# A change to a kernel

A Trainium2 kernel in raw Bass. Each change is traced through the code before it is run; then its result is given, and at the end why.

## The inputs

From the reference program:

~~~python
D_MODEL = 1024
BATCH = 1
SEQ = 1024
DEPTH = 2
DEC_BATCH = 1
DEC_SEQ = 64
PAST_LEN = 2048
CHUNK = 64
N_EVEN = (DEPTH + 1) // 2
N_ODD = DEPTH // 2
HEAD_DIM = 64
Q_BLOCK = 128
LN_EPS = 1e-5
ALPHA = (2 * DEPTH) ** 0.25
BETA = (8 * DEPTH) ** -0.25
D_FF = 4 * D_MODEL
A_HEADS = 8
A_KV_HEADS = 2
A_GROUP = A_HEADS // A_KV_HEADS
WINDOW = 128
WIN_CHUNKS = WINDOW // CHUNK
B_HEADS = 8
B_WIDTH = B_HEADS * HEAD_DIM
W_LORA = 64
A_LORA = 64
G_LORA = 128
B_COLS = 3 * B_WIDTH + W_LORA + A_LORA + G_LORA
RWKV_GN_EPS = 64e-5
C_HEADS = 4
C_VDIM = 2 * HEAD_DIM
C_WIDTH = C_HEADS * C_VDIM
D_HEADS = 8
D_KV_HEADS = 2
D_GROUP = D_HEADS // D_KV_HEADS
IDX_HEADS = 8
IDX_DIM = 64
TOPK_MAX = 256
EVEN_SPLIT = [A_HEADS * HEAD_DIM, A_KV_HEADS * HEAD_DIM, A_KV_HEADS * HEAD_DIM, B_COLS]
COLS_E = sum(EVEN_SPLIT)
COLS_O = sum(ODD_SPLIT)
D_MIX_E = A_HEADS * HEAD_DIM + B_WIDTH
D_MIX_O = C_WIDTH + D_HEADS * HEAD_DIM
kernel_name = 'chunk_streaming_hybrid_encoder_step'
~~~

The reference program's inputs, by name, type and shape:

~~~text
x_prompt: float32 [1, 1024, 1024]
x_sample: float32 [1, 64, 1024]
cache_a_k: float32 [1, 1, 128, 2, 64]
cache_a_v: float32 [1, 1, 128, 2, 64]
state_b_shift: float32 [1, 1, 1, 1792]
state_b_wkv: float32 [1, 1, 8, 64, 64]
cache_c_k: float32 [1, 1, 2048, 4, 2, 64]
cache_c_v: float32 [1, 1, 2048, 4, 128]
cache_d_k: float32 [1, 1, 2048, 2, 64]
cache_d_v: float32 [1, 1, 2048, 2, 64]
cache_d_kidx: float32 [1, 1, 2048, 64]
w_in_even: float32 [1, 1024, 2560]
sink_a: float32 [1, 8]
mu_b: float32 [1, 1792]
w0_b: float32 [1, 512]
w_up_b: float32 [1, 64, 512]
a0_b: float32 [1, 512]
a_up_b: float32 [1, 64, 512]
g_up_b: float32 [1, 128, 512]
k_k_b: float32 [1, 512]
k_a_b: float32 [1, 512]
r_k_b: float32 [1, 8, 64]
lnx_g_b: float32 [1, 512]
lnx_b_b: float32 [1, 512]
w_out_even: float32 [1, 1024, 1024]
w_in_odd: float32 [1, 1024, 2888]
lam_q1_c: float32 [1, 64]
lam_k1_c: float32 [1, 64]
lam_q2_c: float32 [1, 64]
lam_k2_c: float32 [1, 64]
subln_g_c: float32 [1, 128]
w_out_odd: float32 [1, 1024, 1024]
ln_mix_g: float32 [2, 1024]
ln_mix_b: float32 [2, 1024]
ln_ffn_g: float32 [2, 1024]
ln_ffn_b: float32 [2, 1024]
w_ff_up: float32 [2, 1024, 4096]
w_ff_down: float32 [2, 4096, 1024]
~~~

## The kernel

This version passes the check below. Parts that the changes do not touch are left out, as marked.

~~~python
import math
import numpy as np
import concourse.bass as bass
from concourse import mybir
F32 = mybir.dt.float32
F32R = mybir.dt.float32r
F16 = mybir.dt.float16
BF16 = mybir.dt.bfloat16
ALU = mybir.AluOpType
ACT = mybir.ActivationFunctionType
AX = mybir.AxisListType
D = 1024
KD = D // 128
TP = 1024
TS = 64
TE = TP + TS
NB = 3
TB = -(-TE // (2 * NB)) * 2
T = NB * TB
# ... lines 20 to 43 left out
CONST = {}
# ... lines 45 to 49 left out
    CONST[_n] = (_at, _c)
    _at += _c
NCONST = _at
# ... lines 53 to 87 left out
class Steps:
    def __init__(self, nc, name, steps):
        self.sem, self.steps, self.at = nc.alloc_semaphore(name), list(steps), 0
# ... lines 91 to 98 left out
def ds(start, n):
    return bass.ds(start, n) if not isinstance(start, int) else slice(start, start + n)
# ... lines 101 to 111 left out
def bank(m, b):
    return m.ps[:, b * 512:(b + 1) * 512]
def linear_out(m, buf):
    return m.ps[:, buf * 2048:(buf + 1) * 2048].rearrange("p (b t) -> p b t", b=4)[:, 0:NB, 0:TB]
def heads4(ap):
    return ap.rearrange("p (h c) -> p h c", h=4)
SLOTS = 4
HIGHS = 2
RING = (SLOTS + HIGHS) * 1024
def rounded(m, ap):
    size, over = math.prod(ap.shape[1:]), (m.arena_at // 4 + ap.offset) % 8
    key = (ap.offset, size)
    if key not in m.rounded:
        m.rounded[key] = m.nc.alloc_sbuf_tensor_at(f"rounded_{ap.offset}_{size}", [128, over + size], F32R,
                                                   offset=m.arena_at + 4 * (ap.offset - over))
    whole = m.rounded[key][:, over:over + size]
    return whole if len(ap.shape) == 2 else whole.rearrange("p (k c) -> p k c", k=ap.shape[1])
class Ring:
    def __init__(self, m):
        nc, self.m = m.nc, m
        self.loaded = [nc.alloc_semaphore(f"weights_loaded{s}") for s in range(SLOTS)]
# ... lines 133 to 136 left out
        self.x_high, self.x_split = nc.alloc_semaphore("operand_high"), nc.alloc_semaphore("operand_split")
        self.next = (0, [0] * SLOTS, 0, 0)
    def begin(self, at, ndma, pieces, tiles):
        self.pieces, self.loads, self.operands, self.tiles = self.next
        self.ndma = ndma
        self.next = (self.pieces + pieces,
                     [n + len(range(s, pieces, SLOTS)) * ndma * 16 for s, n in enumerate(self.loads)],
                     self.operands + 8, self.tiles + tiles)
        arena = self.m.arena
        self.low = arena[:, at:at + SLOTS * 1024].rearrange("p (s k c) -> p s k c", s=SLOTS, k=8)
        self.high = arena[:, at + SLOTS * 1024:at + RING].rearrange("p (s k c) -> p s k c", s=HIGHS, k=8)
        return self
    def load(self, sp, at, u, first, pairs):
        if not first or u >= SLOTS:
            sp.wait_ge(self.used, at + (self.pieces + u + 1 - SLOTS))
        for dst, src in pairs(self.low[:, u % SLOTS]):
            sp.dma_start(dst, src).then_inc(self.loaded[u % SLOTS], 16)
    def split(self, dve, at, fills, u, first):
        nc, m = self.m.nc, self.m
        low, high = self.low[:, u % SLOTS], self.high[:, u % HIGHS]
        dve.wait_ge(self.loaded[u % SLOTS], fills * 16 * self.ndma + (self.loads[u % SLOTS] + (u // SLOTS + 1) * 16 * self.ndma))
        if not first or u >= HIGHS:
            dve.wait_ge(self.used, at + (self.pieces + u + 1 - HIGHS))
        nc.vector.tensor_copy(rounded(m, high), low).then_inc(self.weights_high, 1)
        dve.wait_ge(self.weights_high, at + (self.pieces + u + 1))
        nc.vector.tensor_tensor(rounded(m, low), low, rounded(m, high), ALU.subtract).then_inc(self.weights_split, 1)
    def multiply(self, pe, at, u, x_high, x_low, ready=None):
        nc, m = self.m.nc, self.m
        pe.wait_ge(self.weights_split, at + (self.pieces + u + 1))
        low, high = self.low[:, u % SLOTS], self.high[:, u % HIGHS]
# ... lines 167 to 177 left out
def linear(m, name, tiles, loads, ndma, parts, operand, evacuate, on_vector=False, then=None, norm=None):
# ... lines 179 to 181 left out
    ring = m.linears.begin(m.ring, ndma, tiles, tiles)
    high = m.high.rearrange("p (k t) -> p k t", k=8)
    with nc.Block() as block:
        @block.sync
        def _(sp):
            def fill(i, first):
                for u in range(per):
                    ring.load(sp, i * per, u, first, lambda slot: loads(i, u, slot))
            repeat(sp, parts, fill)
        @block.gpsimd
        def _(pool):
            if on_vector:
                for u in range(tiles):
                    sum_square(m, u)
        @block.tensor
        def _(pe):
            if norm:
                norm.tensor(pe)
            def multiply(i, first):
                for u in range(per):
                    if norm and first and u == 1:
                        norm.scales_read(pe)
                    if not first or u >= 2:
                        pe.wait_ge(ring.freed, i * per + (ring.tiles + u - 1))
                    ready = (lambda k: pe.wait_ge(ring.x_split, ring.operands + k + 1)) if first and u == 0 else None
                    ring.multiply(pe, i * per, u, lambda k: high[:, k, :], operand, ready)
            repeat(pe, [(0, 1), (1, rounds)], multiply)
        def leave(engine, i, u):
            engine.wait_ge(ring.used, i * per + (ring.pieces + u + 1))
            evacuate(engine, i * per + u, linear_out(m, u % 2)).then_inc(ring.freed, 1)
            if then:
                engine.wait_ge(ring.freed, i * per + (ring.tiles + u + 1))
                then(i * per + u)
        @block.scalar
        def _(act):
            if norm:
                norm.scalar(act, ring, high)
            else:
                for k in range(8):
                    nc.scalar.activation(rounded(m, high[:, k, :]), operand(k), ACT.Copy).then_inc(ring.x_high, 1)
            if on_vector:
                for u in range(tiles):
                    act.wait_ge(ring.freed, ring.tiles + u + 1)
                    square_tile(m, m.x[:, u, :], u)
            else:
                repeat(act, [(0, 1), (1, rounds)], lambda i, first: [leave(act, i, u) for u in range(per)])
        @block.vector
        def _(dve):
            if norm:
                norm.vector(dve, ring, high, lambda: ring.split(dve, 0, 0, 0, True))
            def body(i, first):
                for u in range(per):
                    if not (norm and first and u == 0):
                        ring.split(dve, i * per, i, u, first)
                    if first and u == 0 and not norm:
                        for k in range(8):
                            dve.wait_ge(ring.x_high, ring.operands + k + 1)
                            nc.vector.tensor_tensor(rounded(m, operand(k)), operand(k), rounded(m, high[:, k, :]),
                                                    ALU.subtract)\
                                .then_inc(ring.x_split, 1)
# ... lines 242 to 249 left out
def sum_tile(m, tile, u):
# ... lines 251 to 253 left out
    else:
        nc.vector.wait_ge(m.tile_summed, m.tiles_summed)
        nc.vector.tensor_tensor(m.sum, m.sum, tile, ALU.add).then_inc(m.tile_summed, 1)
# ... lines 257 to 262 left out
def sum_square(m, u):
# ... lines 264 to 267 left out
    else:
        nc.gpsimd.wait_ge(m.square_summed, m.squares + u)
        nc.gpsimd.tensor_tensor(m.square_sum, m.square_sum, m.squares_of[:, u % 2, :], ALU.add)\
            .then_inc(m.square_summed, 1)
def place_sums(m, tiles):
    m.squares += 8
    m.sum, m.square_sum, m.squares_of = tiles[:, 0, :], tiles[:, 1, :], tiles[:, 2:4, :]
def join(m, pool, joined):
    high = m.high.rearrange("p (k t) -> p k t", k=8)
    for k in range(8):
        m.nc.gpsimd.tensor_tensor(m.x[:, k, :], rounded(m, m.x[:, k, :]), rounded(m, high[:, k, :]), ALU.add)\
            .then_inc(joined, 1)
def weight_view(w):
    return w.rearrange("(k p) c -> p k c", p=128)
def halves(slot, src):
    return [(slot[:, 0:4], src[:, 0:4]), (slot[:, 4:8], src[:, 4:8])]
def grouped_columns(slot, w, base, a):
# ... lines 285 to 296 stand in the diff
    edge = m.arena[:, at + 2 * T:at + 2 * T + 28].rearrange("p (k e) -> p k e", e=2)
    lastc = m.arena[:, at + 2 * T + 28:at + 2 * T + 56]
    lastr = m.arena[:, at + 2 * T + 64:at + 2 * T + 192]
    assert at + 2 * T + 192 <= m.limit - 8 * T
    shifts = 14
# ... lines 302 to 318 stand in the diff
                    .then_inc(stored, 16)
            sp.wait_ge(stored, 32)
        @block.tensor
        def _(pe):
# ... lines 323 to 337 stand in the diff
                    .then_inc(ring.freed, 1)
        @block.vector
        def _(dve):
            def shift(j):
                x, d = p[:, EVEN_TILES[j], :], diff[:, j % 2]
                dve.wait_ge(ring.freed, ring.tiles + j + 1)
                nc.vector.tensor_copy(lastc[:, j:j + 1], x[:, TP - 1:TP])
                nc.vector.tensor_copy(lastc[:, 14 + j:15 + j], x[:, TE - 1:TE])
                nc.vector.tensor_scalar(edge[:, j, 0:1], x[:, 0:1], -1.0, None, ALU.mult)
                nc.vector.tensor_tensor(edge[:, j, 1:2], m.col(ROWS["shift"] + j), x[:, TP:TP + 1], ALU.subtract)\
                    .then_inc(*S.step(f"edge{j}"))
                nc.vector.tensor_tensor(d[:, 1:T], x[:, 0:T - 1], x[:, 1:T], ALU.subtract).then_inc(*S.step(f"diff{j}"))
                dve.wait_ge(S.sem, S.done(0, f"diff{j}"))
                nc.vector.tensor_copy(d[:, 0:T:TP], edge[:, j, :]).then_inc(*S.step(f"first{j}"))
                dve.wait_ge(S.sem, S.done(0, f"first{j}"))
# ... lines 353 to 364 stand in the diff
            nc.vector.tensor_copy(lastr[0:28, :], bank(m, 3)[0:28, 0:128]).then_inc(last_moved, 1)
def tile_of(p, tile):
    if isinstance(tile, int):
        return p[:, tile, :]
    return p[:, ds(tile, 1), :].rearrange("p a t -> p (a t)")
ODD_TILES = ([("idx", 2816, 17)] + [("ck", 512 + 128 * a, 4 + a) for a in range(4)] + [("dk", 2048, 16)]
# ... lines 371 to 373 left out
ODD_TURNED = [u for u, (name, _, _) in enumerate(ODD_TILES) if name in ("idx", "ck", "dk", "cv", "dv")]
def project_odd(m, norm):
    nc, io = m.nc, m.io
    w = weight_view(io["w_in_odd"][0])
    rest = m.arena[:, m.after_x + 18 * T:m.after_x + 18 * T + 9 * 640 + 72]
# ... lines 379 to 382 left out
    tiles = len(ODD_TILES)
    ring = m.linears.begin(m.ring, 2, tiles, tiles)
    high = m.high.rearrange("p (k t) -> p k t", k=8)
    norm.dest = p[:, 8:16, :]
    kept, values_stored = nc.alloc_semaphore("x1_kept"), nc.alloc_semaphore("values_stored")
    stored = [nc.alloc_semaphore(f"rows_stored{i}") for i in range(2)]
    turned, rows = nc.alloc_semaphore("rows_turned_pe"), nc.alloc_semaphore("rows_moved")
# ... lines 390 to 392 left out
    groups = [(0, 4), (4, 8), (8, 9)]
    staged = [p[:, 14 + i, 0:512].rearrange("p (t c) -> p t c", t=4) for i in range(2)]
    def loads(u, slot):
        name, at, _ = ODD_TILES[u]
        if name == "idx":
            return [(slot[:, :, 0:72], w[:, :, at:at + 72]), (slot[:, :, 72:128], w[:, :, 0:56])]
        if name == "dq":
            return grouped_columns(slot, w, 1536, at // 64)
        return halves(slot, w[:, :, at:at + 128])
# ... lines 402 to 409 left out
    with nc.Block() as block:
        @block.sync
        def _(sp):
# ... lines 413 to 434 left out
            for u in range(tiles):
                ring.load(sp, 0, u, True, lambda slot: loads(u, slot))
                if u == 3:
                    sp.wait_ge(ring.x_high, ring.operands + 8)
                    sp.dma_start(io["x_kept"], p[:, 8:16, :].rearrange("p k t -> p (k t)")).then_inc(kept, 16)
# ... lines 440 to 442 left out
                if v == keys[0]:
                    sp.wait_ge(turned, group_at(v, 2) + 1)
# ... lines 445 to 450 left out
            for i in range(2):
                sp.wait_ge(stored[i], 16 * len(keys) * len(groups) // 2)
            sp.wait_ge(values_stored, 16 * 4)
        @block.tensor
        def _(pe):
            norm.tensor(pe)
            def turn(u, g):
# ... lines 458 to 461 left out
                pe.wait_ge(ring.freed, ring.tiles + u + 1)
                wide = 72 if name == "idx" else 128
                a, z = groups[g]
                for t in range(a, z):
                    tokens = slice(t * 128, min(t * 128 + 128, TE))
                    last = nc.tensor.transpose(bank(m, 3 + 4 * (n % 2))[0:tokens.stop - tokens.start,
                                                                        (t - a) * 128:(t - a) * 128 + wide],
                                               p[0:wide, tile, tokens], m.c("ident")[0:wide, 0:wide])
                last.then_inc(turned, 1)
            for u in range(tiles):
                if u == 1:
                    norm.scales_read(pe)
                if u >= 2:
                    pe.wait_ge(ring.freed, ring.tiles + u - 1)
                def ready(k):
                    if u == 0:
                        pe.wait_ge(ring.x_split, ring.operands + k + 1)
# ... lines 479 to 482 left out
        def _(act):
# ... lines 484 to 486 left out
            for u in range(tiles):
                name, _, tile = ODD_TILES[u]
                if name == "cv" and tile == 8:
                    act.wait_ge(kept, 16)
                if name == "iq":
                    act.wait_ge(turned, group_at(ODD_TURNED[-1], 2) + 1)
                    for i in range(2):
                        act.wait_ge(stored[i], 16 * len(keys) * len(groups) // 2)
                act.wait_ge(ring.used, ring.pieces + u + 1)
                nc.scalar.activation(blocks(p[:, tile, :]), linear_out(m, u % 2), ACT.Copy).then_inc(ring.freed, 1)
# ... lines 497 to 542 left out
def project_out(m, name, w, mixed, grouped):
# ... lines 544 to 546 left out
    def loads(i, u, slot):
        cols = ds(i * 512 + 128 * u, 128)
        return [(slot[0:64, grouped:grouped + 4], by_group[0][:, :, cols]),
                (slot[64:128, grouped:grouped + 4], by_group[1][:, :, cols]),
                (slot[:, plain:plain + 4], rows[:, plain:plain + 4, cols])]
    place_sums(m, m.p[:, 8 + grouped:12 + grouped, :])
    linear(m, name, 8, loads, 3, [(0, 1), (1, 2)], mixed, add_residual(m), on_vector=True,
           then=lambda tile: sum_tile(m, m.x[:, tile, :], tile))
def mlp(m, layer, norm):
# ... lines 556 to 560 left out
    m.acc, high, hidden, hidden_high = (m.arena[:, w + n * 8 * T:w + (n + 1) * 8 * T]
                                        .rearrange("p (k t) -> p k t", k=8) for n in range(4))
    assert w + 32 * T + RING <= m.limit
    ring = m.linears.begin(w + 32 * T, 2, 64, 0)
# ... lines 565 to 569 left out
    with nc.Block() as block:
        @block.sync
        def _(sp):
            def fill(q, first):
                for u in range(8):
                    ring.load(sp, q * 16, u, first,
                              lambda slot: halves(slot, up[:, :, ds(q * D + 128 * u, 128)]))
                for u in range(8):
                    ring.load(sp, q * 16, 8 + u, first,
                              lambda slot: halves(slot, down[:, ds(q * 8, 8), 128 * u:128 * u + 128]))
            repeat(sp, quarters, fill)
        @block.gpsimd
        def _(pool):
            for u in range(8):
                sum_square(m, u)
        @block.tensor
        def _(pe):
            norm.tensor(pe)
            def multiply(q, first):
                for u in range(8):
# ... lines 590 to 595 left out
                    ready = (lambda k: pe.wait_ge(ring.x_split, ring.operands + k + 1)) if first and u == 0 else None
                    ring.multiply(pe, q * 16, u, lambda k: high[:, k, :], lambda k: m.x[:, k, :], ready)
                for u in range(8):
# ... lines 599 to 602 left out
                    ready = (lambda k: pe.wait_ge(hidden_split, q * 8 + (had + k + 1))) if u == 0 else None
# ... lines 604 to 620 left out
        def _(dve):
            def split_hidden(q, u):
                dve.wait_ge(squared, q * 8 + (had + u + 1))
                nc.vector.tensor_copy(rounded(m, hidden_high[:, u, :]), hidden[:, u, :]).then_inc(hidden_rounded, 1)
                dve.wait_ge(hidden_rounded, q * 8 + (had + u + 1))
                nc.vector.tensor_tensor(rounded(m, hidden[:, u, :]), hidden[:, u, :],
                                        rounded(m, hidden_high[:, u, :]),
                                        ALU.subtract).then_inc(hidden_split, 1)
            def add(q, u):
                dve.wait_ge(ring.used, q * 16 + (ring.pieces + 9 + u))
                acc = blocks(m.acc[:, u, :])
                if isinstance(q, int) and q == 0:
                    nc.vector.scalar_tensor_tensor(out=acc, in0=acc, scalar=ALPHA, in1=linear_out(m, u % 2),
                                                   op0=ALU.mult, op1=ALU.add).then_inc(added, 1)
                else:
                    nc.vector.tensor_tensor(acc, acc, linear_out(m, u % 2), ALU.add).then_inc(added, 1)
# ... lines 637 to 652 left out
class Norm:
    def __init__(self, m, name, gain, shift, source=None, split=True):
        nc = m.nc
        self.m, self.gain, self.shift, self.split = m, gain, shift, split
# ... lines 657 to 688 left out
    def scalar(self, act, ring=None, high=None):
# ... lines 690 to 696 left out
        for k in range(8):
# ... lines 698 to 700 left out
            if self.split:
                act.wait_ge(self.G.sem, self.G.done(0, f"g{k}"))
                nc.scalar.activation(rounded(m, high[:, k, :]), self.dest[:, k, :], ACT.Copy).then_inc(ring.x_high, 1)
    def vector(self, dve, ring=None, high=None, early=None):
# ... lines 705 to 712 left out
        def low(k):
            dve.wait_ge(ring.x_high, ring.operands + k + 1)
            tt(rounded(m, m.x[:, k, :]), self.dest[:, k, :], rounded(m, high[:, k, :]), ALU.subtract)\
                .then_inc(ring.x_split, 1)
# ... lines 717 to 720 left out
        tt(self.small[:, 1, :], self.sums[:, 1, 0:9], self.small[:, 0, :], ALU.subtract).then_inc(*self.V.step("var"))
# ... lines 722 to 728 left out
        nc.vector.scalar_tensor_tensor(out=self.diag, in0=m.c("ident").unsqueeze(1).to_broadcast([128, 9, 128]),
# ... lines 730 to 737 left out
        for k in range(8):
            normal(k)
            if self.split and k >= 2:
                low(k - 2)
# ... lines 742 to 769 stand in the diff
            n = 0
            for name, src, count in by_rows:
                act.dma_start(rows[ROWS[name]:ROWS[name] + count, :],
                              src[0].rearrange("(k p) -> k p", p=128)).then_inc(params, 16)
# ... lines 774 to 779 left out
                act.dma_start(rows[ROWS[name]:ROWS[name] + 16, :],
                              io[src].rearrange("l (k p) -> (l k) p", p=128)).then_inc(params, 16)
            act.dma_start(m.sink, io["sink_a"].partition_broadcast(128).rearrange("p a h -> p (a h)"))\
               .then_inc(sinks, 16)
# ... lines 784 to 811 stand in the diff
                    at = (t % 2) * 1024 + k * 128
                    last = nc.tensor.transpose(m.ps[:, at:at + n], natural[0:n, t, k * 128:(k + 1) * 128],
                                               m.c("ident")[0:n, 0:n])
                last.then_inc(turned, 1)
            pe.wait_ge(params, 16 * 14)
            nc.tensor.transpose(bank(m, 4)[:, 0:128], rows, m.c("ident")).then_inc(turned, 1)
def window_attention(m):
    nc, io = m.nc, m.io
    w = m.work
# ... lines 821 to 830 left out
    top, low, total, sink_e, inv = (st[:, 8 * n:8 * n + 8] for n in range(5))
# ... lines 832 to 836 left out
    with nc.Block() as block:
# ... lines 838 to 853 left out
        def _(pool):
            nc.gpsimd.memset(qz, 0.0)
            join(m, pool, m.joined)
        @block.tensor
        def _(pe):
            def turn(bk, src, n, name):
                nc.tensor.transpose(bank(m, bk)[0:n, 0:128], src, m.c("ident")).then_inc(*pre.step(name))
            for t in range(9):
                n = 128 if t < 8 else TS
                if t >= 4:
                    pe.wait_ge(prev.sem, prev.done(0, f"v{t - 4}"))
                turn(t % 4, vT[:, t * 128:t * 128 + n], n, f"v{t}")
            pe.wait_ge(cached, 32)
            turn(4, kcache, 128, "kc")
            turn(5, kT[:, TP - 128:TP], 128, "k7")
            turn(6, kT[:, TP:TE], TS, "k8")
        @block.vector
        def _(dve):
            for t in range(9):
                n = 128 if t < 8 else TS
                dve.wait_ge(pre.sem, pre.done(0, f"v{t}"))
                nc.vector.tensor_copy(vn[0:n, t, :], bank(m, t % 4)[0:n, 0:128]).then_inc(*prev.step(f"v{t}"))
            for name, bk, dst in (("kc", 4, kct), ("k7", 5, out_rows[:, 0, :]), ("k8", 6, out_rows[0:64, 1, :])):
                dve.wait_ge(pre.sem, pre.done(0, name))
                n = dst.shape[0]
                nc.vector.tensor_copy(dst, bank(m, bk)[0:n, 0:128]).then_inc(*prev.step(name))
    names = ("a_scores", "a_probs_turned", "a_out", "a_rows_turned", "a_q", "a_probs_moved", "a_rows_moved")
    PS, PT, PO, PU, AQ, AM, AU = (Steps(nc, n, [n]) for n in names)
    VP = Steps(nc, "a_logits", [f"logits{h}" for h in range(4)] + ["max", "top", "low"])
    VN = Steps(nc, "a_norm", ["sum", "inv", "norm"])
    AE = Steps(nc, "a_exps", [f"exp{h}" for h in range(4)] + ["sink"])
    kept = nc.alloc_semaphore("x_kept")
# ... lines 886 to 893 left out
    def tiles(t):
        return (1,) if kind(t) == "first" else (0, 1)
    def rows_of(t, j):
        return TS if kind(t) == "sample" and j == 1 else 128
    with nc.Block() as block:
        @block.sync
        def _(sp):
            sp.dma_start(io["x_kept"], m.arena[:, m.x_at:m.x_at + 8 * T]).then_inc(kept, 16)
            sp.wait_ge(kept, 16)
        def rounds(engine, body):
            body(0, 1)
            with engine.Fori(1, NQ - 1) as t:
                body(t, t + 1)
            body(NQ - 1, NQ)
            body(NQ, None)
# ... lines 909 to 911 left out
        def _(act):
            def take_wait(t, place):
                if not isinstance(t, int):
                    idle = m.om[:, 5 + place:6 + place]
                    nc.scalar.activation(idle, idle, ACT.Copy)
            def load(t, g):
                n = TS if kind(t) == "sample" else 128
                if waits(t):
                    ended(act, PS, t * 2 + (g - 2))
                take_wait(t, g)
                half = slice(64 * g, 64 * g + 64)
                nc.scalar.activation(qz[half, 4 * g:4 * g + 4, 0:n], q[half, :, ds(t * 128, n)], ACT.Copy,
                                     scale=SCALE).then_inc(*one(AQ))
            def exponentials(t, g):
                a, z = keys(t)
                act.wait_ge(VP.sem, VP.done(t * 2 + g, "low"))
# ... lines 928 to 971 left out
        def _(dve):
            def prepare(t, g):
# ... lines 974 to 989 left out
                nc.vector.tensor_scalar(low[:, mine], low[:, mine], -1.0, None, ALU.mult).then_inc(*VP.step("low"))
# ... lines 991 to 1077 left out
def rwkv_prepare(m):
    nc, io = m.nc, m.io
# ... lines 1080 to 1089 left out
    sg, cum, before, tmp = (m.arena[:, w + n * T:w + n * T + T] for n in range(4))
# ... lines 1091 to 1101 left out
    om = m.om
# ... lines 1103 to 1105 left out
    with nc.Block() as block:
        @block.sync
        def _(sp):
            sp.dma_start(wa_up[0:64], io["w_up_b"][0]).then_inc(loaded, 16)
            sp.dma_start(wa_up[64:128], io["a_up_b"][0]).then_inc(loaded, 16)
            sp.dma_start(m.g_up, io["g_up_b"][0]).then_inc(loaded, 16)
        @block.tensor
        def _(pe):
            pe.wait_ge(loaded, 48)
            for h in range(4):
                cols = slice(128 * h, 128 * h + 128)
# ... lines 1117 to 1198 left out
def rwkv_chunks(m):
    nc, io = m.nc, m.io
# ... lines 1201 to 1203 left out
    slot = {n: m.arena[:, m.x_at + i * 256:m.x_at + (i + 1) * 256] for i, n in enumerate(names)}
# ... lines 1205 to 1249 left out
    def multiply(steps, name, t, *terms):
        out = psum(name, t)
        for h in range(4):
            for i, (lhsT, rhs) in enumerate(terms):
                for o in (0, 64):
                    last = nc.tensor.matmul(out[o:o + 64, h, :], tile(lhsT, t)[o:o + 64, h, :],
                                            tile(rhs, t)[o:o + 64, h, :], start=(i == 0), stop=(i == len(terms) - 1))
        last.then_inc(*steps.step(name))
# ... lines 1258 to 1276 left out
    def tensor(pe):
# ... lines 1278 to 1298 left out
        for t in range(NCHUNK + 1):
            following = t < NCHUNK
            for i, n in enumerate(LEVELS):
# ... lines 1302 to 1308 left out
                turned, passed = beside[n]
# ... lines 1310 to 1392 left out
    def scalar(act):
        def turned(name, t):
# ... lines 1395 to 1414 left out
        def _(pool):
            nc.gpsimd.memset(slot["S"], 0.0).then_inc(cleared, 1)
        @block.vector
        def _(dve):
            dve.wait_ge(cleared, 1)
            vector(dve)
        @block.scalar
        def _(act):
            scalar(act)
# ... lines 1424 to 1445 left out
        def _(sp):
            for h in range(8):
                o = 64 * (h % 2)
                sp.dma_start(heads4(slot["state_in"])[o:o + 64, h // 2, :], io["state_b_wkv"][0, 0, h])\
                  .then_inc(st_load, 16)
            for n in range(2):
                sp.wait_ge(st_move, 2 * n + 1)
                for h in range(8):
                    o = 64 * (h % 2)
                    sp.dma_start(heads_out[n][h], heads4(slot["state_out"])[o:o + 64, h // 2, :])\
                      .then_inc(stored, 16)
            sp.wait_ge(stored, 32 * 8)
# ... lines 1458 to 1472 left out
        def _(sp):
            sp.dma_start(m.arena[:, m.x_at:m.x_at + 8 * T], m.io["x_kept"]).then_inc(back, 16)
            sp.wait_ge(back, 16)
# ... lines 1476 to 1550 left out
def odd_attention(m):
    nc, io = m.nc, m.io
# ... lines 1553 to 1587 left out
    low, inv, best, lam_rows = small[:, 0:2], small[:, 8:16], small[:, 16:24], small[:, 24:25]
# ... lines 1589 to 1603 left out
    turned, moved = nc.alloc_semaphore("probs_turned"), nc.alloc_semaphore("probs_moved")
# ... lines 1605 to 1608 left out
    index_q, index_made, index_relu, index_read = (
        nc.alloc_semaphore(f"index_{n}") for n in ("queries", "made", "relu", "read"))
# ... lines 1611 to 1613 left out
    ready = nc.alloc_semaphore("o_ready")
# ... lines 1615 to 1619 left out
        def _(pool):
            for a in (q.rearrange("p h q -> p (h q)"), q_s, qi.rearrange("p h q -> p (h q)"),
                      qi_s.rearrange("p b q -> p (b q)"), on_d):
                nc.gpsimd.memset(a, 0.0)
        @block.sync
        def _(sp):
            c = io["consts"]
            sp.dma_start(probs[:, 0:TP], c[:, CONST["distP"][0]:CONST["distP"][0] + TP]).then_inc(dist_loaded, 16)
            sp.dma_start(both, c[:, CONST["both"][0]:CONST["both"][0] + 128]).then_inc(dist_loaded, 16)
            sp.dma_start(on[:, 0, 0:128], c[:, CONST["corner"][0]:CONST["corner"][0] + 128]).then_inc(dist_loaded, 16)
            sp.wait_ge(free, 1)
            sp.dma_start(probs, c[:, CONST["distS"][0]:CONST["distS"][0] + LS]).then_inc(dist_loaded, 16)
# ... lines 1632 to 1635 left out
            nc.vector.tensor_copy(ident16, m.c("ident"))
# ... lines 1637 to 1651 left out
        t.qt, t.sample = qt, qt == NQ
        t.n = TS if t.sample else 128
        t.cols = slice(qt * 128, qt * 128 + t.n)
# ... lines 1655 to 1657 left out
    def queries(qt, kind):
# ... lines 1659 to 1661 left out
        tiles = -(-t.nk // 128)
        cuts = list(range(0, tiles - 1 if t.sample else tiles, 3 if t.sample else 4)) + [tiles]
        t.groups = list(zip(cuts, cuts[1:]))
        t.penal = kind == "D" and t.nk > TOPK
        t.qtile = 0 if kind == "C" else 8
        t.load = t.sample and kind == "C"
# ... lines 1668 to 1672 left out
        t.turned = count_on("turned", 4 * t.per)
# ... lines 1674 to 1741 left out
        at, width = (0, 128) if t.sample else (h * 128, 128) if t.kind == "C" else (h * 64, 64)
# ... lines 1743 to 1753 left out
    def unit_tensor(pe, t, i, h, after):
        r = i + t.round
        pe.wait_ge(t.f.E[h].sem, t.f.E[h].done(r, "exp"))
        groups = groups_of(t, h)
# ... lines 1758 to 1800 left out
        act.wait_ge(t.f.V[h].sem, t.f.V[h].done(r, "low"))
# ... lines 1802 to 1998 left out
    with nc.Block() as block:
# ... lines 2000 to 2021 left out
        def _(act):
            for before, run in runs:
# ... lines 2024 to 2036 left out
                def body(t, i, after):
                    for h in t.f.units:
                        if after:
                            load_queries(act, *after, h)
                        groups = groups_of(t, h)
# ... lines 2042 to 2081 left out
        def _(sp):
# ... lines 2083 to 2111 left out
            sp.dma_start(second, io["x_kept"]).then_inc(x_back, 16)
            sp.wait_ge(x_back, 16)
def diff_finish(m):
# ... lines 2115 to 2120 left out
    ready = nc.alloc_semaphore("f_ready")
    with nc.Block() as block:
        @block.tensor
        def _(pe):
            pe.wait_ge(ready, 1)
            for h in range(4):
                pe.wait_ge(A.sem, A.done(h, "sq"))
                for b in range(NB):
                    last = nc.tensor.matmul(m.ps[:, b * 512:b * 512 + TB], ones, sq[:, b * TB:(b + 1) * TB],
                                            start=True, stop=True)
                last.then_inc(*P.step("sum"))
        @block.scalar
        def _(act):
            for h in range(4):
                nc.scalar.activation(sq, m.p[:, h, :], ACT.Square).then_inc(*A.step("sq"))
                act.wait_ge(P.sem, P.done(h, "sum"))
                if h:
                    act.wait_ge(V.sem, V.done(h - 1, "normal"))
                nc.scalar.activation(blocks(rstd), linear_out(m, 0), ACT.Sqrt, bias=m.eps(0)).then_inc(*A.step("std"))
        @block.vector
        def _(dve):
            nc.vector.memset(ones, 1.0 / 128)
            nc.vector.tensor_scalar(gain[:, 0:1], m.col(ROWS["subln"]), 1.0 - LAM_INIT, None, ALU.mult)\
                .then_inc(ready, 1)
            dve.wait_ge(ready, 1)
            for h in range(4):
                dve.wait_ge(A.sem, A.done(h, "std"))
                nc.vector.reciprocal(rstd, rstd).then_inc(*V.step("rstd"))
                dve.wait_ge(V.sem, V.done(h, "rstd"))
                nc.vector.scalar_tensor_tensor(out=m.p[:, h, :], in0=m.p[:, h, :], scalar=gain[:, 0:1], in1=rstd,
                                               op0=ALU.mult, op1=ALU.mult).then_inc(*V.step("normal"))
def store(m, norm):
    nc, io = m.nc, m.io
    rows = m.arena[:, m.work:m.work + 2 * D].rearrange("p (s d) -> p s d", s=2)
    turned, moved = nc.alloc_semaphore("y_turned"), nc.alloc_semaphore("y_moved")
    stored = [nc.alloc_semaphore(f"y_stored{s}") for s in range(2)]
    with nc.Block() as block:
        @block.scalar
        def _(act):
            norm.scalar(act)
        @block.tensor
        def _(pe):
# ... lines 2163 to 2165 left out
            for t in range(9):
                n = 128 if t < 8 else TS
                if t >= 2:
                    pe.wait_ge(moved, t - 1)
                for k in range(8):
                    at = (t % 2) * 1024 + k * 128
                    last = nc.tensor.transpose(m.ps[0:n, at:at + 128], m.x[:, k, t * 128:t * 128 + n], m.c("ident"))
                last.then_inc(turned, 1)
        @block.vector
        def _(dve):
            norm.vector(dve)
            for t in range(9):
                n = 128 if t < 8 else TS
                dve.wait_ge(turned, t + 1)
                if t >= 2:
                    dve.wait_ge(stored[t % 2], 16 * (t // 2))
                nc.vector.tensor_copy(rows[0:n, t % 2, :], m.ps[0:n, (t % 2) * 1024:(t % 2) * 1024 + 1024])\
                    .then_inc(moved, 1)
        @block.sync
        def _(sp):
            for t in range(9):
                sp.wait_ge(moved, t + 1)
                out = io["y_prompt"][0, t * 128:t * 128 + 128] if t < 8 else io["y_sample"][0]
                sp.dma_start(out, rows[0:128 if t < 8 else TS, t % 2, :]).then_inc(stored[t % 2], 16)
            sp.wait_ge(stored[0], 16 * 5)
            sp.wait_ge(stored[1], 16 * 4)
def build(nc, io):
    io["x_kept"] = nc.dram_tensor("x_kept", (128, KD * T), F32, kind="Internal").ap()
    m = Core()
    m.nc, m.io = nc, io
    columns = 53200
    m.arena_at = (nc.sbuf_base + 31) // 32 * 32
    m.arena = nc.alloc_sbuf_tensor("arena", [128, columns], F32)
    m.rounded = {}
    m.ps = nc.alloc_psum_tensor("psum", [128, 4096], F32)
    at = [0]
# ... lines 2202 to 2204 left out
    m.nconst = CONST["distP"][0]
    m.const = room(m.nconst)
    m.cols = room(128)
# ... lines 2208 to 2210 left out
    m.om = room(8)
    m.c = lambda name: m.const[:, CONST[name][0]:CONST[name][0] + CONST[name][1]]
    m.eps = lambda n: m.c("eps")[:, n:n + 1]
    m.col = lambda n: m.cols[:, n:n + 1]
    m.linears = Ring(m)
    m.joined = nc.alloc_semaphore("x_joined")
    m.tile_summed, m.tiles_summed = nc.alloc_semaphore("tile_summed"), 0
    m.tile_squared, m.square_summed, m.squares = (nc.alloc_semaphore("tile_squared"),
                                                  nc.alloc_semaphore("square_summed"), -8)
    m.mlp_sems = [nc.alloc_semaphore(f"mlp_{n}")
                  for n in ("relu", "added", "squared", "hidden_high", "hidden_split")]
    room(-at[0] % 8)
    m.x_at = at[0]
    m.x = room(KD * T).rearrange("p (k t) -> p k t", k=KD)
# ... lines 2225 to 2236 stand in the diff
    rwkv_prepare(m)
    rwkv_chunks(m)
    rwkv_finish(m)
    m.ring = m.work
    project_out(m, "out0", io["w_out_even"][0], lambda k: m.p[:, k, :], 0)
    m.work = after_x
    mlp(m, 0, Norm(m, "ln0", ROWS["mixg"], ROWS["mixb"]))
    norm = Norm(m, "ln1", ROWS["ffng"], ROWS["ffnb"], m.acc)
    m.p = m.arena[:, after_x:after_x + 18 * T].rearrange("p (k t) -> p k t", k=18)
    m.work = after_x + 18 * T + (9 * 640 + 72)
    m.ring = m.odd_work = m.work
    assert m.ring + RING <= columns - 8 * T
# ... lines 2249 to 2251 left out
    m.ring = m.work
    project_out(m, "out1", io["w_out_odd"][0], lambda k: m.p[:, k if k < 4 else 4 + k, :], 4)
    m.work = after_x
# ... lines 2255 to 2269 left out
def kernel(**inputs):
# ... lines 2271 to 2273 left out
    arrays, io = {}, {}
    for name in _INS:
        a = np.ascontiguousarray(inputs[name])
        arrays[f"in_{name}"] = a
        io[name] = nc.dram_tensor(f"in_{name}", a.shape, F32, kind="ExternalInput").ap()
    arrays["in_consts"] = constants()
    io["consts"] = nc.dram_tensor("in_consts", (128, NCONST), F32, kind="ExternalInput").ap()
    for name, shape in _OUTS:
        io[name] = nc.dram_tensor(f"out_{name}", shape, F32, kind="ExternalOutput").ap()
# ... lines 2283 to 2285 left out
~~~

## The check

Each version is built for the chip and then run in the instruction-level simulator with its race detector on. The run must end, and the outputs must be finite and agree with the reference within bounds. A version can fail by a data race, a semaphore race, a deadlock, NaN or inf, wrong values, a read of memory that it has not written, or a refusal by the build. The simulator fills memory that was never written with NaN and refuses most reads of bytes that still belong to an earlier tile.

## Change 1, to the kernel above

~~~diff
--- before.py
+++ after.py
@@ -285,12 +285,17 @@
     return [(slot[:, :, 64 * g:64 * g + 64], w[:, :, base + 256 * g + 64 * a:base + 256 * g + 64 * a + 64])
             for g in range(2)]
 EVEN_TILES = list(range(4, 16)) + [18, 19, 16, 17, 0, 1, 2, 3]
-def project_even(m):
+def even_loads(m, u, slot):
+    w = weight_view(m.io["w_in_even"][0])
+    tile = EVEN_TILES[u]
+    if tile < 4:
+        return grouped_columns(slot, w, 0, tile)
+    at = {16: 512, 17: 640, 18: 2304, 19: 2432}.get(tile, 256 + 128 * tile)
+    return halves(slot, w[:, :, at:at + 128])
+def project_even(m, ring):
     nc, io = m.nc, m.io
-    w = weight_view(io["w_in_even"][0])
     p = m.p
     tiles = len(EVEN_TILES)
-    ring = m.linears.begin(m.ring, 2, tiles, tiles)
     high = m.high.rearrange("p (k t) -> p k t", k=8)
     at = m.ring + RING
     diff = m.arena[:, at:at + 2 * T].rearrange("p (s t) -> p s t", s=2)
@@ -302,17 +307,12 @@
     S = Steps(nc, "b_shift_dve", sum([[f"edge{j}", f"diff{j}", f"first{j}", f"mixed{j}"] for j in range(shifts)], []))
     last_turned, last_moved = nc.alloc_semaphore("b_last_turned"), nc.alloc_semaphore("b_last_moved")
     stored = nc.alloc_semaphore("b_shift_stored")
-    def loads(u, slot):
-        tile = EVEN_TILES[u]
-        if tile < 4:
-            return grouped_columns(slot, w, 0, tile)
-        at = {16: 512, 17: 640, 18: 2304, 19: 2432}.get(tile, 256 + 128 * tile)
-        return halves(slot, w[:, :, at:at + 128])
     with nc.Block() as block:
         @block.sync
         def _(sp):
-            for u in range(tiles):
-                ring.load(sp, 0, u, True, lambda slot: loads(u, slot))
+            for u in range(SLOTS, tiles):
+                ring.load(sp, 0, u, True, lambda slot: even_loads(m, u, slot))
+            sp.wait_ge(m.consts_loaded, 16)
             sp.wait_ge(last_moved, 1)
             for n, out in enumerate(("b_shift_p", "b_shift_s")):
                 sp.dma_start(io[out][0, 0, 0].rearrange("(k p) -> k p", p=128), lastr[14 * n:14 * n + 14, :])\
@@ -323,15 +323,14 @@
             for u in range(tiles):
                 if u >= 2:
                     pe.wait_ge(ring.freed, ring.tiles + u - 1)
-                ready = (lambda k: pe.wait_ge(ring.x_split, ring.operands + k + 1)) if u == 0 else None
-                ring.multiply(pe, 0, u, lambda k: high[:, k, :], lambda k: m.x[:, k, :], ready)
+                if u == 0:
+                    pe.wait_ge(ring.x_split, ring.operands + 8)
+                ring.multiply(pe, 0, u, lambda k: high[:, k, :], lambda k: m.x[:, k, :])
                 if u == shifts + 2:
                     pe.wait_ge(S.sem, S.done(0, f"edge{shifts - 1}"))
                     nc.tensor.transpose(bank(m, 3)[0:28, 0:128], lastc, m.c("ident")).then_inc(last_turned, 1)
         @block.scalar
         def _(act):
-            for k in range(8):
-                nc.scalar.activation(rounded(m, high[:, k, :]), m.x[:, k, :], ACT.Copy).then_inc(ring.x_high, 1)
             for u in range(tiles):
                 act.wait_ge(ring.used, ring.pieces + u + 1)
                 nc.scalar.activation(blocks(p[:, EVEN_TILES[u], :]), linear_out(m, u % 2), ACT.Copy)\
@@ -353,12 +352,8 @@
                 nc.vector.scalar_tensor_tensor(out=x, in0=d, scalar=m.col(ROWS["mu"] + j), in1=x,
                                                op0=ALU.mult, op1=ALU.add).then_inc(*S.step(f"mixed{j}"))
             for u in range(tiles):
-                ring.split(dve, 0, 0, u, True)
-                if u == 0:
-                    for k in range(8):
-                        dve.wait_ge(ring.x_high, ring.operands + k + 1)
-                        nc.vector.tensor_tensor(rounded(m, m.x[:, k, :]), m.x[:, k, :], rounded(m, high[:, k, :]),
-                                                ALU.subtract).then_inc(ring.x_split, 1)
+                if u:
+                    ring.split(dve, 0, 0, u, True)
                 if 0 <= u - 2 < shifts:
                     shift(u - 2)
             dve.wait_ge(last_turned, 1)
@@ -742,28 +737,39 @@
         if self.split:
             low(6)
             low(7)
-def start(m):
+def start(m, ring):
     nc, io = m.nc, m.io
+    high = rounded(m, m.high.rearrange("p (k t) -> p k t", k=8))
+    low = rounded(m, m.x)
     natural = m.arena[:, m.work:m.work + 9 * D].rearrange("p (t d) -> p t d", t=9)
     rows = m.arena[:, m.work + 9 * D:m.work + 9 * D + 128]
-    consts = nc.alloc_semaphore("consts_loaded")
+    consts = m.consts_loaded = nc.alloc_semaphore("consts_loaded")
     params = nc.alloc_semaphore("params_loaded")
-    prompt = nc.alloc_semaphore("prompt_loaded")
-    sample = nc.alloc_semaphore("sample_loaded")
+    groups = [range(0, 1), range(1, 3), range(3, 6), range(6, 9)]
+    tokens = [nc.alloc_semaphore(f"tokens_loaded{g}") for g in range(len(groups))]
+    padded = nc.alloc_semaphore("tokens_padded")
     sinks = m.sinks_loaded = nc.alloc_semaphore("sinks_loaded")
     cleared = nc.alloc_semaphore("rows_cleared")
     turned = nc.alloc_semaphore("turned")
     moved = nc.alloc_semaphore("turned_moved")
+    raised = nc.alloc_semaphore("tokens_high")
     by_rows = [("mu", io["mu_b"], 14), ("w0", io["w0_b"], 4), ("a0", io["a0_b"], 4), ("kk", io["k_k_b"], 4),
                ("ka", io["k_a_b"], 4), ("lnxg", io["lnx_g_b"], 4), ("lnxb", io["lnx_b_b"], 4),
                ("subln", io["subln_g_c"], 1)]
     with nc.Block() as block:
         @block.sync
         def _(sp):
-            sp.dma_start(m.const, io["consts"][:, 0:m.nconst]).then_inc(consts, 16)
-            sp.dma_start(natural[:, 0:8, :], io["x_prompt"][0].rearrange("(t p) d -> p t d", p=128))\
-              .then_inc(prompt, 16)
-            sp.dma_start(natural[0:TS, 8, :], io["x_sample"][0]).then_inc(sample, 16)
+            assert CONST["ident"][0] == 0
+            sp.dma_start(m.const[:, 0:128], io["consts"][:, 0:128]).then_inc(tokens[0], 16)
+            for g, held in enumerate(groups):
+                for t in held:
+                    if t < 8:
+                        sp.dma_start(natural[:, t, :], io["x_prompt"][0, t * 128:t * 128 + 128])\
+                          .then_inc(tokens[g], 16)
+            sp.dma_start(natural[0:TS, 8, :], io["x_sample"][0]).then_inc(tokens[3], 16)
+            for u in range(SLOTS):
+                ring.load(sp, 0, u, True, lambda slot: even_loads(m, u, slot))
+            sp.dma_start(m.const[:, 128:], io["consts"][:, 128:m.nconst]).then_inc(consts, 16)
         @block.scalar
         def _(act):
             act.wait_ge(cleared, 1)
@@ -784,28 +790,41 @@
             for v, name in enumerate(("lam_q1_c", "lam_k1_c", "lam_q2_c", "lam_k2_c")):
                 act.dma_start(m.lam_in[:, v, :], io[name].partition_broadcast(128).rearrange("p a h -> p (a h)"))\
                    .then_inc(sinks, 16)
+            for t in range(9):
+                n = 128 if t < 8 else TS
+                act.wait_ge(turned, t + 1)
+                nc.scalar.activation(high[:, :, t * 128:t * 128 + n],
+                                     m.ps[:, (t % 2) * 1024:(t % 2) * 1024 + 1024]
+                                     .rearrange("p (k t) -> p k t", k=8)[:, :, 0:n], ACT.Copy).then_inc(raised, 1)
             act.wait_ge(sinks, 16 * 5)
+        @block.gpsimd
+        def _(pool):
+            nc.gpsimd.memset(m.x[:, :, TE:T], 0.0)
+            nc.gpsimd.memset(m.high.rearrange("p (k t) -> p k t", k=8)[:, :, TE:T], 0.0).then_inc(padded, 1)
         @block.vector
         def _(dve):
             nc.vector.memset(m.om, 0.0)
             nc.vector.memset(rows, 0.0).then_inc(cleared, 1)
-            nc.vector.memset(m.x[:, :, TE:T], 0.0)
+            dve.wait_ge(padded, 1)
             for t in range(9):
                 n = 128 if t < 8 else TS
-                dve.wait_ge(turned, t + 1)
-                nc.vector.tensor_copy(m.x[:, :, t * 128:t * 128 + n],
-                                      m.ps[:, (t % 2) * 1024:(t % 2) * 1024 + 1024]
-                                      .rearrange("p (k t) -> p k t", k=8)[:, :, 0:n]).then_inc(moved, 1)
+                cols = slice(t * 128, t * 128 + n)
+                dve.wait_ge(raised, t + 1)
+                nc.vector.tensor_tensor(low[:, :, cols], m.ps[:, (t % 2) * 1024:(t % 2) * 1024 + 1024]
+                                        .rearrange("p (k t) -> p k t", k=8)[:, :, 0:n], high[:, :, cols], ALU.subtract)\
+                    .then_inc(moved, 1)
+            dve.wait_ge(moved, 9)
+            nc.vector.memset(m.om[:, 7:8], 0.0).then_inc(ring.x_split, 8)
+            ring.split(dve, 0, 0, 0, True)
             dve.wait_ge(turned, 10)
             nc.vector.tensor_copy(m.cols, bank(m, 4)[:, 0:128]).then_inc(moved, 1)
         @block.tensor
         def _(pe):
-            pe.wait_ge(consts, 16)
-            pe.wait_ge(prompt, 16)
             for t in range(9):
                 n = 128 if t < 8 else TS
-                if t == 8:
-                    pe.wait_ge(sample, 16)
+                for g, held in enumerate(groups):
+                    if t == held[0]:
+                        pe.wait_ge(tokens[g], 16 * max(2, len(held)))
                 if t >= 2:
                     pe.wait_ge(moved, t - 1)
                 for k in range(8):
@@ -2225,12 +2244,13 @@
     after_x = m.after_x = at[0]
     m.limit = columns
     m.work = after_x
-    start(m)
     m.p = m.arena[:, after_x:after_x + 21 * T].rearrange("p (k t) -> p k t", k=21)
-    m.work = after_x + 21 * T
-    m.ring, m.high = m.work, m.arena[:, columns - 8 * T:columns]
+    m.ring, m.high = after_x + 21 * T, m.arena[:, columns - 8 * T:columns]
     assert m.ring + RING <= columns - 8 * T
-    project_even(m)
+    ring = m.linears.begin(m.ring, 2, len(EVEN_TILES), len(EVEN_TILES))
+    start(m, ring)
+    m.work = m.ring
+    project_even(m, ring)
     window_attention(m)
     m.state = m.arena[:, m.work:m.work + 512]
     m.work += 512
~~~

### Trace

1. Hunks in order.
 - Hunk 1: `even_loads` moves to module level. `project_even(m, ring)` no longer calls `begin`.
 - Hunk 2: SP in `project_even` loads only u = 4..19, then waits `m.consts_loaded` 16.
 - Hunk 3: PE waits `ring.x_split` once at `operands + 8`. The Scalar loop that wrote `high` and incremented `ring.x_high` is removed.
 - Hunk 4: Vector skips `split` for u = 0, and the loop that waited on `x_high` and incremented `x_split` is removed.
 - Hunk 5: `start(m, ring)` gets F32R views of `m.high` and `m.x`, semaphores `tokens_loaded0..3`, `tokens_padded` and `tokens_high`, split token DMAs, four weight loads, and a const load in two parts.
 - Hunk 6: in `start`, Scalar writes `high` from PSUM (`raised`). GpSimd clears the padding. Vector writes `low` as PSUM minus `high` (`moved`), then a memset on `om[:, 7:8]` adds 8 to `x_split`, then `split` of u = 0. PE waits per group.
 - Hunk 7: `build` sets `m.p`, `m.ring` and `m.high`, calls `begin`, then `start`, then sets `m.work = m.ring`.

2. Space. TB = 364 and T = 1092. `natural` plus `rows` cover after_x to after_x + 9216 + 128 = after_x + 9344. The ring starts at after_x + 21·1092 = after_x + 22932. The early weight loads therefore do not touch the token staging. `high` occupies 53200 − 8736 = 44464 upward, and `assert m.ring + RING <= columns - 8 * T` keeps the ring below it. `m.work` is still after_x inside `start`, and afterwards after_x + 21T as before.

3. Can a group wait pass early, or never? Group 0: ident plus token tile 0 is 2 DMAs, 32, and the wait is 16·max(2,1) = 32. Group 1 (t = 1, 2): 32 against 32. Group 2 (3, 4, 5): 48 against 48. Group 3 (6, 7 and the sample): 48 against 48. Each wait asks for the whole total of its own semaphore, so the partial-count hazard of DMA increments does not arise. `assert CONST["ident"][0] == 0` covers the ident piece; the line filling `CONST` is left out.

4. PSUM turns. Tile t uses banks 0–1 (even) or 2–3 (odd). t = 0: PE writes, `turned` = 1, Scalar reads, `raised` = 1, Vector reads, `moved` = 1. t = 2: PE waits `moved` ≥ 1, and Vector's tile 0 came after Scalar's tile 0. t = 8: `moved` ≥ 7, which covers tile 6. Do Scalar and Vector meet in one bank? Vector at t waits `raised` t + 1, while Scalar at t + 1 is in the other pair; Scalar at t + 2 needs `turned` t + 3, hence `moved` t + 1. They stay apart. The parameter transpose goes to bank 4.

5. Operand rules. The Vector subtract has one PSUM tensor and one SBUF tensor. Scalar reads PSUM and writes SBUF. GpSimd touches only SBUF. `rounded` with a three-dimensional view makes 8·1092 elements and rearranges with k = 8. The padding is written under F32 and later read by the matmul as F32R; values are 0, which are equal in either form, and whether the builder objects to that writer is not printed. The padding lies in columns 1088..1091, disjoint from the tile writes, and Vector waits `padded` 1.

6. First weights. `load` for u = 0..3 has `first` true and u < SLOTS, so it does not wait. `split` for u = 0 waits `loaded[0]` ≥ 0 + 0 + 1·16·2 = 32, and two half DMAs give 32. `weights_high` and `weights_split` become 1. In `project_even`, u = 1 continues to 2. At u = 4 SP waits `used` ≥ 1, which PE supplies after u = 0. These counts keep their old sequence.

7. `x_split`. Vector waits `moved` 9, so all `low` writes are done and, through `raised`, all `high` writes too. The memset then adds 8. PE in `project_even` waits 0 + 8. Total after the linear is 8, matching the `self.operands + 8` in `begin`.

8. Consts. The rest of the table is needed after ident; SP waits 16 in `project_even` before that block ends. The printed reads in `project_even` use only `m.c("ident")` and `m.cols`, the latter filled from `rows`.

9. `x_high`. Who increments it for the first linear now? The removed line was `nc.scalar.activation(rounded(m, high[:, k, :]), m.x[:, k, :], ACT.Copy).then_inc(ring.x_high, 1)`, eight times. Its replacement in `start` ends with `.then_inc(raised, 1)`, and `raised` is a new semaphore "tokens_high". The Vector memset compensates only `ring.x_split`. So `x_high` leaves `project_even` at 0, where it used to be 8.

10. Does a later wait count on those eight? `begin` starts from `self.next = (0, [0] * SLOTS, 0, 0)` and records `self.operands + 8` for every call. The even projection gets operands = 0 and the next linear gets 8. The next printed one is `project_out(m, "out0", ...)`, which calls `linear` without `norm`. Its Scalar increments `x_high` from 0 to 8. Its Vector executes `dve.wait_ge(ring.x_high, ring.operands + k + 1)`: for k = 0 that is ≥ 9, for k = 7 that is ≥ 16. The semaphore stops at 8, so k = 0 never passes.

11. What else stops? With Vector held at k = 0, `x_split` stays 8. PE at u = 0 uses `ready`, waiting `x_split` ≥ 9, so it never finishes piece 0. `used` does not advance, no tile is evacuated, `freed` stays put, and Scalar waits on it in `act.wait_ge(ring.freed, ring.tiles + u + 1)`. Nothing in that block breaks the cycle. An extra `x_high` increment in left-out code is not visible; had one existed, the old counts would have been ahead of their waits.

12. Remaining places. `om` is cleared by Vector, and the second memset on column 7 follows the wait on `moved` 9. `join` still adds rounded `m.x` and rounded `high`, which hold low and high parts as before. The `turned` 10 wait for `m.cols` is unchanged. No earlier race was found.

13. Ranking. The missing eight increments of `x_high` are certain on every schedule and are met at the first linear after the even projection. The F32 padding write is the only earlier uncertainty, and nothing printed turns it into a refusal. The forecast is a hang in `out0`, with Vector waiting for 9 on a semaphore that ends at 8.

Verdict before the run: it deadlocks (chance of passing: 3 in 100).

### Result

The version read memory that it had not written, or went out of bounds.

~~~text
RuntimeError: Attempt to read data for sbuf tensor rounded_44464_1092_314 (id: 11) accessed memory that's potentially conflicting with
  - rounded_44464_8736_49 (line 125, 
~~~

## Trying a fix

The message, cut after "line 125,", refuses a read through `rounded_44464_1092_314` because its bytes conflict with `rounded_44464_8736_49`. Offset 44464 is 53200 − 8·1092, the start of `m.high`. `start` now writes through one 8·1092 = 8736 view, while `project_even` passes slices `high[:, k, :]` of 1092; `rounded` keys by offset and size, so each slice gets another tensor. The new `high = rounded(m, m.high...)` sets this off; `low` repeats it on `m.x`, and the F32 padding memsets leave columns 1088 to 1091 to `arena`. The repair must give writer and reader one tensor. Resolving contained slices inside `rounded` keeps the one-instruction writes; padding needs F32R copies. Steps 9 to 11's missing eight `x_high` increments are also supplied.

~~~diff
--- before.py
+++ after.py
@@ -121,8 +121,9 @@
 def rounded(m, ap):
     size, over = math.prod(ap.shape[1:]), (m.arena_at // 4 + ap.offset) % 8
-    key = (ap.offset, size)
+    key = next((k for k in m.rounded if k[0] <= ap.offset and ap.offset + size <= k[0] + k[1]), (ap.offset, size))
     if key not in m.rounded:
         m.rounded[key] = m.nc.alloc_sbuf_tensor_at(f"rounded_{ap.offset}_{size}", [128, over + size], F32R,
                                                    offset=m.arena_at + 4 * (ap.offset - over))
+    over = (m.arena_at // 4 + key[0]) % 8 + ap.offset - key[0]
     whole = m.rounded[key][:, over:over + size]
     return whole if len(ap.shape) == 2 else whole.rearrange("p (k c) -> p k c", k=ap.shape[1])
@@ -798,13 +799,12 @@
                                      .rearrange("p (k t) -> p k t", k=8)[:, :, 0:n], ACT.Copy).then_inc(raised, 1)
             act.wait_ge(sinks, 16 * 5)
-        @block.gpsimd
-        def _(pool):
-            nc.gpsimd.memset(m.x[:, :, TE:T], 0.0)
-            nc.gpsimd.memset(m.high.rearrange("p (k t) -> p k t", k=8)[:, :, TE:T], 0.0).then_inc(padded, 1)
         @block.vector
         def _(dve):
-            nc.vector.memset(m.om, 0.0)
+            nc.vector.memset(m.om, 0.0).then_inc(padded, 1)
             nc.vector.memset(rows, 0.0).then_inc(cleared, 1)
             dve.wait_ge(padded, 1)
+            for part in (low, high):
+                nc.vector.tensor_copy(part[:, :, TE:T],
+                                      m.om[:, 0:T - TE].unsqueeze(1).to_broadcast([128, 8, T - TE]))
             for t in range(9):
                 n = 128 if t < 8 else TS
@@ -815,4 +815,5 @@
                     .then_inc(moved, 1)
             dve.wait_ge(moved, 9)
+            nc.vector.memset(m.om[:, 6:7], 0.0).then_inc(ring.x_high, 8)
             nc.vector.memset(m.om[:, 7:8], 0.0).then_inc(ring.x_split, 8)
             ring.split(dve, 0, 0, 0, True)
~~~

Slices of `m.x` and `m.high` now resolve to the tensors that `start` writes, padding included, so the refused read has one owner. `x_high` leaves the first linear at 8, which lets `out0` reach 9 to 16. The risks are later regions that resolve into an earlier, larger view, and the broadcast source of the padding copy. Both sides of a later region use the same lookup, so a pass is more likely than not. Chance of passing: 66 in 100.

The patched version was refused by the build.

~~~text
DOES NOT COMPILE: (TensorTensor: I-2106)Source Kernel "kernel:"File "kernel.py",line 279 [INTERNAL_ERROR] [NCC_IBIR228] State buffer allocation failed: total size of tensors that need to be allocated in state buffer to execute I-2106 exceeds state buffer per-partition capacity.
Total accessed bytes per partition: 282696
Tensor details:
rounded_2992_8736_50: 34944 Bytes per Partition and total of: 4472832 Bytes in SB
rounded_44464_8736_49: 34944 Bytes per Partition and total of: 4472832 Bytes in SB
arena: 212800 Bytes per Partition and total of: 27238400 Bytes in SB
SB partition size: 229376
[cut]
~~~

### A second try, on top of the first

The first try's patch fell short: the build charges an instruction the full size of each tensor it touches. Line 279 of the message, likely the add in `join`, touches `arena` (212800 bytes) and both wide views (34944 each), a listed total of 282696 against 229376. The lookup in `rounded` made those narrow reads name the wide tensors. The padding copy has the same slip: 212800 + 34944 = 247744. Whether the later waits hold is not shown. This repair keeps one owner per byte with narrow tensors: `start` writes the eight 1092-column tensors its readers name, padding included, and `rounded` returns to its old form. A narrow tensor is 4368 bytes plus alignment, so two fit beside `arena`. Eight writes per token tile make the `raised` and `moved` counts eightfold.

~~~diff
--- before.py
+++ after.py
@@ -121,9 +121,8 @@
 def rounded(m, ap):
     size, over = math.prod(ap.shape[1:]), (m.arena_at // 4 + ap.offset) % 8
-    key = next((k for k in m.rounded if k[0] <= ap.offset and ap.offset + size <= k[0] + k[1]), (ap.offset, size))
+    key = (ap.offset, size)
     if key not in m.rounded:
         m.rounded[key] = m.nc.alloc_sbuf_tensor_at(f"rounded_{ap.offset}_{size}", [128, over + size], F32R,
                                                    offset=m.arena_at + 4 * (ap.offset - over))
-    over = (m.arena_at // 4 + key[0]) % 8 + ap.offset - key[0]
     whole = m.rounded[key][:, over:over + size]
     return whole if len(ap.shape) == 2 else whole.rearrange("p (k c) -> p k c", k=ap.shape[1])
@@ -741,6 +740,7 @@
 def start(m, ring):
     nc, io = m.nc, m.io
-    high = rounded(m, m.high.rearrange("p (k t) -> p k t", k=8))
-    low = rounded(m, m.x)
+    whole = m.high.rearrange("p (k t) -> p k t", k=8)
+    high = [rounded(m, whole[:, k, :]) for k in range(8)]
+    low = [rounded(m, m.x[:, k, :]) for k in range(8)]
     natural = m.arena[:, m.work:m.work + 9 * D].rearrange("p (t d) -> p t d", t=9)
     rows = m.arena[:, m.work + 9 * D:m.work + 9 * D + 128]
@@ -795,7 +795,8 @@
                 n = 128 if t < 8 else TS
                 act.wait_ge(turned, t + 1)
-                nc.scalar.activation(high[:, :, t * 128:t * 128 + n],
-                                     m.ps[:, (t % 2) * 1024:(t % 2) * 1024 + 1024]
-                                     .rearrange("p (k t) -> p k t", k=8)[:, :, 0:n], ACT.Copy).then_inc(raised, 1)
+                for k in range(8):
+                    at = (t % 2) * 1024 + k * 128
+                    nc.scalar.activation(high[k][:, t * 128:t * 128 + n], m.ps[:, at:at + n], ACT.Copy)\
+                        .then_inc(raised, 1)
             act.wait_ge(sinks, 16 * 5)
         @block.vector
@@ -805,14 +806,15 @@
             dve.wait_ge(padded, 1)
             for part in (low, high):
-                nc.vector.tensor_copy(part[:, :, TE:T],
-                                      m.om[:, 0:T - TE].unsqueeze(1).to_broadcast([128, 8, T - TE]))
+                for k in range(8):
+                    nc.vector.tensor_copy(part[k][:, TE:T], m.om[:, 0:T - TE])
             for t in range(9):
                 n = 128 if t < 8 else TS
                 cols = slice(t * 128, t * 128 + n)
-                dve.wait_ge(raised, t + 1)
-                nc.vector.tensor_tensor(low[:, :, cols], m.ps[:, (t % 2) * 1024:(t % 2) * 1024 + 1024]
-                                        .rearrange("p (k t) -> p k t", k=8)[:, :, 0:n], high[:, :, cols], ALU.subtract)\
-                    .then_inc(moved, 1)
-            dve.wait_ge(moved, 9)
+                dve.wait_ge(raised, 8 * (t + 1))
+                for k in range(8):
+                    at = (t % 2) * 1024 + k * 128
+                    nc.vector.tensor_tensor(low[k][:, cols], m.ps[:, at:at + n], high[k][:, cols], ALU.subtract)\
+                        .then_inc(moved, 1)
+            dve.wait_ge(moved, 8 * 9)
             nc.vector.memset(m.om[:, 6:7], 0.0).then_inc(ring.x_high, 8)
             nc.vector.memset(m.om[:, 7:8], 0.0).then_inc(ring.x_split, 8)
@@ -828,5 +830,5 @@
                         pe.wait_ge(tokens[g], 16 * max(2, len(held)))
                 if t >= 2:
-                    pe.wait_ge(moved, t - 1)
+                    pe.wait_ge(moved, 8 * (t - 1))
                 for k in range(8):
                     at = (t % 2) * 1024 + k * 128
~~~

Every byte of the two operands is now written through the narrow tensor that the linear and `join` name, and no patched instruction touches more than `arena` and one narrow view. Vector waits for 8·(t + 1) before reading a tile's banks, and PE for 8·(t − 1) before reusing them, so the bank order stays. A fault outside these lines, or a refusal of the short padding copies, could still show; the narrow forms match what passed before. Chance of passing: 74 in 100.

The patched version passed the check.

The run confirms the patches together: the narrow views mend the naming fault, and the eight `x_high` increments remove the hang that was forecast. Neither the increments nor the padding copies were tested alone, and the patched version was not run on a chip. Given up are the one write per engine and token tile, now eight, and GpSimd's clearing of the padding, now Vector's. "`arena` and one narrow view" is wrong for Vector's subtract, which touches two and no `arena`.

## Why change 1 failed

Each `key = (ap.offset, size)` in `rounded` makes its own tensor, and the simulator holds most reads to the tensor under which the bytes were written. Before the change `rounded(m, high[:, k, :])` was both the writing and the reading name. The reader is likely PE's first multiply, whose body is left out. PE waits for `x_split`, which is raised only after Vector's wait for the whole `moved` count, and that follows every `raised` wait. So for this read only the checker objects; a chip was not run.

The build showed a second rule: an instruction is charged the whole of every tensor that it names, even where it reads one slice. With `arena` at 212800 of 229376 bytes, an alias of 34944 bytes therefore has to be kept away from instructions that also name `arena`.

The trace in hindsight. Step 5 computed "8·1092 elements" and stopped, never comparing that key with the 1092-element keys of the readers. Step 12 said that `join` "still adds rounded `m.x` and rounded `high`, which hold low and high parts as before"; the bytes do, but under a different tensor name. Step 5 also left the F32 padding writer open; the patched version rewrites it, and no run tested it alone.

Step 13's ranking fails, and with it the verdict of a deadlock: the bad read comes before `out0`. Steps 9 to 11 nevertheless hold on the printed counts, though the failing run never got that far.

To carry over. When a change makes a producer write through a whole-tensor alias allocated at a fixed address, compute the alias key used by each reader of those bytes. For most reads, equal addresses and correct semaphores do not satisfy this checker if the reader's slice is a separately allocated tensor. Before widening the readers to match, add up the full sizes of the tensors that each instruction names.
